# A change to a kernel

A Trainium2 kernel in Tile for eight cores. Each change is traced through the code before it is run; then its result is given, and at the end why.

## The inputs

From the reference program:

~~~python
D_MODEL = 1024
BATCH = 1
SEQ = 512
DEPTH = 2
CHUNK = 64
N_A_LAYERS = DEPTH // 2
N_B_LAYERS = DEPTH - N_A_LAYERS
EPS = 1e-6
RET_HEADS = 4
RET_DK = D_MODEL // RET_HEADS
RET_DV = 2 * RET_DK
RET_QK = RET_HEADS * RET_DK
RET_V = RET_HEADS * RET_DV
RET_IN = 2 * RET_QK + 2 * RET_V
ROPE_BASE = 10000.0
DIFF_HEAD_DIM = 64
DIFF_HEADS = D_MODEL // (2 * DIFF_HEAD_DIM)
DIFF_QK = DIFF_HEADS * 2 * DIFF_HEAD_DIM
DIFF_V = DIFF_HEADS * 2 * DIFF_HEAD_DIM
Q_BLOCK = 128
N_GROUPS = 4
EXPERTS_PER_GROUP = 4
N_EXPERTS = N_GROUPS * EXPERTS_PER_GROUP
TOP_K_IN_GROUP = 2
EXPERT_HIDDEN = D_MODEL
ROUTE_BLOCK = 128
kernel_name = 'yoco_retention_diffattn_hmoe_adaln'
_drawn_inputs = setup_float32
def setup_float32(seed: int = 0) -> dict:
    key = jax.random.key(0)
    ks = jax.random.split(key, 32)
    f32 = jnp.float32
    D = D_MODEL
    def nrm(k, shape, fan_in):
        return jax.random.normal(k, shape, f32) * (fan_in ** -0.5)
    def gain(k, shape):
        return 1.0 + 0.02 * jax.random.normal(k, shape, f32)
    def small(k, shape):
        return 0.01 * jax.random.normal(k, shape, f32)
    return {
        'x': jax.random.normal(ks[0], (BATCH, SEQ, D), f32),
        'c': jax.random.normal(ks[1], (BATCH, D), f32),
        'ada_w': nrm(ks[2], (DEPTH, D, 6 * D), D),
        'ada_b': small(ks[3], (DEPTH, 6 * D)),
        'norm_mix': gain(ks[4], (DEPTH, D)),
        'norm_ffn': gain(ks[5], (DEPTH, D)),
        'ret_w_in': nrm(ks[6], (N_A_LAYERS, D, RET_IN), D),
        'ret_gn': gain(ks[7], (N_A_LAYERS, RET_V)),
        'ret_w_out': nrm(ks[8], (N_A_LAYERS, RET_V, D), RET_V),
        'kv_ada_w': nrm(ks[9], (D, 2 * D), D),
        'kv_ada_b': small(ks[10], (2 * D,)),
        'kv_norm': gain(ks[11], (D,)),
        'kv_w': nrm(ks[12], (D, DIFF_QK + DIFF_V), D),
        'k_norm': gain(ks[13], (DIFF_HEAD_DIM,)),
        'diff_w_q': nrm(ks[14], (N_B_LAYERS, D, DIFF_QK), D),
        'q_norm': gain(ks[15], (N_B_LAYERS, DIFF_HEAD_DIM)),
        'diff_lam': 0.1 * jax.random.normal(ks[16], (N_B_LAYERS, 4, DIFF_HEAD_DIM), f32),
        'diff_subln': gain(ks[17], (N_B_LAYERS, 2 * DIFF_HEAD_DIM)),
        'diff_w_out': nrm(ks[18], (N_B_LAYERS, DIFF_V, D), DIFF_V),
        'moe_w_group': nrm(ks[19], (DEPTH, D, N_GROUPS), D),
        'moe_b_group': small(ks[20], (DEPTH, N_GROUPS)),
        'moe_w_expert': nrm(ks[21], (DEPTH, D, N_EXPERTS), D),
        'moe_b_expert': small(ks[22], (DEPTH, N_EXPERTS)),
        'moe_w1': nrm(ks[23], (DEPTH, N_EXPERTS, D, EXPERT_HIDDEN), D),
        'moe_w3': nrm(ks[24], (DEPTH, N_EXPERTS, D, EXPERT_HIDDEN), D),
        'moe_w2': nrm(ks[25], (DEPTH, N_EXPERTS, EXPERT_HIDDEN, D), EXPERT_HIDDEN),
    }
def setup_float32(seed=0):
    import zlib
    import numpy as np
    out = dict(_drawn_inputs(seed))
    spreads = {}
    factors = {'kv_ada_b': 3.821,
     'kv_norm': 6.432,
     'k_norm': 6.265,
     'q_norm': 8.0,
     'diff_lam': 2.876,
     'diff_subln': 4.726,
     'moe_b_group': 3.62,
     'moe_b_expert': 3.964}
    for name, (base, spread) in spreads.items():
        noise = np.random.default_rng([zlib.crc32(name.encode()), seed]).standard_normal(out[name].shape)
        drawn = base * np.exp(spread * noise) if base else spread * noise
        out[name] = jnp.asarray(drawn.astype(out[name].dtype))
    for name, factor in factors.items():
        out[name] = (out[name] * factor).astype(out[name].dtype)
    return out
def setup_inputs():
    return {k: jnp.asarray(v).astype(jnp.bfloat16) for k, v in setup_float32(0).items()}
~~~

## The kernel

This version passes the check below.

~~~python
import math
import numpy as np
from concourse import mybir
import concourse.bass as bass
from concourse.kernels.custom_comms import mesh
G = [list(range(8))]
F32 = mybir.dt.float32
F16 = mybir.dt.float16
BF = mybir.dt.bfloat16
ALU = mybir.AluOpType
ACT = mybir.ActivationFunctionType
AX = mybir.AxisListType
EPS = 1e-6
D = 1024
T = 512
LI = 0.8 - 0.6 * math.exp(-0.3)
def input_shard_spec():
    return {}
def _tables():
    half = 128
    inv = (np.float32(1.0) / (np.float32(10000.0) ** (np.arange(half, dtype=np.float32) / np.float32(half)))).astype(np.float32)
    ang = (np.arange(T, dtype=np.float32)[None, :] * inv[:, None]).astype(np.float32)
    cos = np.cos(ang.astype(np.float64)).astype(np.float32)
    sin = np.sin(ang.astype(np.float64)).astype(np.float32)
    dec = np.zeros((5, 128, T), np.float64)
    p = np.arange(128)[:, None]
    c = np.arange(T)[None, :]
    for h in range(4):
        lg = np.log1p(-(2.0 ** (-5.0 - h)))
        dec[h] = np.where(c >= p, np.exp(np.maximum(c - p, 0) * lg), 0.0) / 16.0
    return cos, sin, dec.astype(np.float32)
def kernel(tc, ins, outs):
    nc = tc.nc
    cos_np, sin_np, dec_np = _tables()
    cos_d = nc.inline_tensor(cos_np, name="cos_tab")
    sin_d = nc.inline_tensor(sin_np, name="sin_tab")
    dec_d = nc.inline_tensor(dec_np, name="dec_tab")
    id_d = nc.inline_tensor(np.eye(128, dtype=np.float32), name="id_tab")
    blk = np.zeros((128, 128), np.float32)
    blk[:64, :64] = 1
    blk[64:, 64:] = 1
    blk_d = nc.inline_tensor(blk, name="blk_tab")
    tri_d = nc.inline_tensor(np.triu(np.ones((128, 128), np.float32), 1), name="tri_tab")
    io_d = nc.inline_tensor(np.tile(np.arange(1, 513, dtype=np.float32), (128, 1)).astype(np.float16), name="iota_tab")
    ip_d = nc.inline_tensor((np.arange(128)[:, None] + 128 * np.arange(4)[None, :] + 1).astype(np.float32), name="iop_tab")
    sl_np = np.zeros((8, 128, 4), np.float16)
    for r in range(8):
        sl_np[r, :, r // 2] = 1
    sel_d = nc.inline_tensor(sl_np, name="sel_tab")
    pid = nc.sync.partition_id()
    head = (pid >> 1) & 3
    V, S, PE, GP, SY = nc.vector, nc.scalar, nc.tensor, nc.gpsimd, nc.sync
    from contextlib import ExitStack
    es = ExitStack()
    K = es.enter_context(tc.sbuf_pool(name="K", bufs=1))
    DR = es.enter_context(tc.tile_pool(name="DR", bufs=1, space=bass.MemoryType.DRAM))
    def gate(t, dep):
        n = dep.shape[0]
        GP.tensor_copy(t[0:n, 0:8:2, 0:1], dep.unsqueeze(2))
    crow = K.tile([8, 128], BF, name="crow")
    SY.dma_start(out=crow[:], in_=ins["c"][0].rearrange("(k p) -> k p", p=128))
    id32 = K.tile([128, 128], F32, name="id32")
    S.dma_start(out=id32[:], in_=id_d[:, :])
    W = {}
    WN = ["w1a", "w3a", "w1b", "w3b", "w2a", "w2b"]
    def wtile(nm, l):
        W[nm] = K.tile([128, 8, D], BF, name=nm + l, tag=nm)
        return W[nm]
    vh = pid & 1
    def wload(nm, l):
        src = ins["moe_" + nm[:2]]
        t = W[nm][:].rearrange("p k f -> p (k f)").rearrange("p (g f) -> p g f", g=2)
        for gg in range(2):
            e = head + 4 * (gg + (2 if nm[2] == "b" else 0))
            for q in range(2):
                if nm[1] == "2":
                    SY.dma_start(out=t[:, gg, 2048 * q:2048 * q + 2048].rearrange("p (k f) -> p k f", k=2),
                                 in_=src[l, bass.ds(e, 1), bass.ds(vh * 512 + 256 * q, 256), :].rearrange("a (k p) f -> p (a k) f", p=128))
                else:
                    SY.dma_start(out=t[:, gg, 2048 * q:2048 * q + 2048].rearrange("p (k f) -> p k f", k=4),
                                 in_=src[l, bass.ds(e, 1), 512 * q:512 * q + 512, bass.ds(vh * 512, 512)].rearrange("a (k p) f -> p (a k) f", p=128))
    E2 = wtile("w2b", "e")
    E2f = E2[:].rearrange("p k f -> p (k f)")
    wA = E2f[:, 0:2048].rearrange("p (k f) -> p k f", k=8)
    wB0 = E2f[:, 2048:6144].rearrange("p (k f) -> p k f", k=8)
    wo = E2f[:, 6144:8192].rearrange("p (j f) -> p j f", j=2)
    E1 = wtile("w2a", "e")
    E1f = E1[:].rearrange("p k f -> p (k f)")
    wq, wk, wv, wg = (E1f[:, i * 2048:(i + 1) * 2048].rearrange("p (k f) -> p k f", k=8) for i in range(4))
    wB1 = wtile("w3b", "e")
    ada_w, ada_b = ins["ada_w"], ins["ada_b"]
    awv = [ada_w[l].rearrange("(k p) f -> p k f", p=128) for l in range(2)]
    kvav = ins["kv_ada_w"].rearrange("(k p) f -> p k f", p=128)
    SY.dma_start(out=wA, in_=awv[0][:, :, bass.ds(pid * 256, 256)])
    bA = K.tile([2, 128], BF, name="bA")
    SY.dma_start(out=bA[:], in_=ada_b[0:1, bass.ds(pid * 256, 256)].rearrange("a (j p) -> (a j) p", p=128))
    xs = K.tile([128, 4, D], BF, name="xs", tag="hk")
    S.dma_start(out=xs[:], in_=ins["x"][0].rearrange("(c q) d -> q c d", q=128))
    nmr = K.tile([8, 128], BF, name="nmr")
    S.dma_start(out=nmr[:], in_=ins["norm_mix"][0].rearrange("(k p) -> k p", p=128))
    win = ins["ret_w_in"][0].rearrange("(k p) f -> p k f", p=128)
    SY.dma_start(out=wq, in_=win[:, :, bass.ds(head * 256, 256)])
    SY.dma_start(out=wk, in_=win[:, :, bass.ds(head * 256 + 1024, 256)])
    T0cm = tc.sbuf_pool(name="T0", bufs=1)
    R = T0cm.__enter__()
    E3 = K.tile([128, 8, T], F32, name="E3", tag="rbx")
    cos, sin, dec = E3[:, 4, :], E3[:, 5, :], E3[:, 6, :]
    SY.dma_start(out=cos, in_=cos_d[:, :])
    SY.dma_start(out=sin, in_=sin_d[:, :])
    SY.dma_start(out=wv, in_=win[:, :, bass.ds(pid * 256 + 2048, 256)])
    xo16 = R.tile([64, D], BF, name="xo16", tag="yT")
    for c in range(4):
        SY.dma_start(out=xo16[c * 16:(c + 1) * 16, :], in_=ins["x"][0, bass.ds(pid * 16 + c * 128, 16), :])
    id16 = K.tile([128, 128], F16, name="id16")
    V.tensor_copy(id16[:], id32[:])
    one1 = K.tile([1, 128], F32, name="one1")
    V.memset(one1[:], 1.0)
    mh = K.tile([128, 1], F32, name="mh")
    V.memset(mh[:], -0.5)
    epsc = K.tile([128, 1], F32, name="epsc")
    V.memset(epsc[:], EPS)
    ones32 = K.tile([128, 1], F32, name="ones32")
    V.memset(ones32[:], 1.0)
    onesb = K.tile([128, 128], BF, name="onesb")
    V.memset(onesb[:], 1.0)
    def rsq(t, n):
        V.tensor_scalar(t, t, 1.0 / n, EPS, ALU.mult, ALU.add)
        GP.tensor_tensor(t, t, mh[0:t.shape[0], :].to_broadcast(list(t.shape)), ALU.pow)
    xcur = K.tile([64, D], F32, name="xcur")
    I16 = mybir.dt.int16
    pouti = K.tile([128, 4, 1026], I16, name="pout")
    pout = pouti[:].bitcast(F16)
    def a2a(dst, src):
        mesh.tile_mesh_alltoall_device(tc, dst, src, "R (S p) c f -> S (c p) R f", sizes=dict(c=4, p=16), replica_groups=G)
    def ag(dst, src):
        mesh.tile_mesh_allgather_device(tc, dst, src, "R (c p) f -> S (R p) c f", sizes=dict(c=4, p=16), replica_groups=G)
    cT = K.tile([128, 8, 2], F16, name="cT")
    x16 = K.tile([128, 4, D], F16, name="x16", tag="x16")
    hT = K.tile([128, 8, T], F16, name="hT", tag="hT")
    colA = K.tile([128, 16], F32, name="colA")
    nmT = K.tile([128, 8], F32, name="nmT")
    a1 = K.tile([128, 8], F32, name="a1")
    ada0 = DR.tile([8, 4, 128], F32, name="ada0")
    ada1 = DR.tile([8, 8, 128], F32, name="ada1")
    def ada(AP, wt, bt, nb, tg):
        pa = AP.tile([128, nb, 2], F32, name="pa", tag=tg)
        for j in range(nb):
            for k in range(8):
                PE.matmul(pa[:, j, :], wt[:, k, j * 128:(j + 1) * 128], cT[:, k, :], start=(k == 0), stop=(k == 7))
        ac = K.tile([128, nb], F32, name="ac%d" % nb)
        V.tensor_reduce(ac[:], pa[:], AX.X, ALU.add)
        pr = AP.tile([nb, 128], F32, name="pr", tag=tg)
        PE.transpose(pr[:], ac[:], id32[:])
        rw = R.tile([nb, 128], F32, name="rw%d" % nb)
        V.tensor_tensor(rw[:], pr[:], bt[:], ALU.add)
        return rw
    with tc.psum_pool(name="AP", bufs=1) as AP:
        ca = R.tile([8, 128], F32, name="ca")
        S.activation(ca[:], crow[:], ACT.Silu)
        pc = AP.tile([128, 8], F32, name="pc", tag="pc")
        PE.transpose(pc[:], ca[:], id32[0:8, 0:8])
        V.tensor_copy(cT[:, :, 0], pc[:])
        V.tensor_tensor(cT[:, :, 1], pc[:], cT[:, :, 0], ALU.subtract)
        rA = ada(AP, wA, bA, 2, "pa")
        gA = R.tile([16, 128], F32, name="gA")
        mesh.tile_mesh_allgather_device(tc, gA[:], rA[:], "R j f -> S (R j) f", replica_groups=G)
        nm32 = R.tile([8, 128], F32, name="nm32")
        V.tensor_copy(nm32[:], nmr[:])
        pn = AP.tile([128, 8], F32, name="pn", tag="pc")
        PE.transpose(pn[:], nm32[:], id32[0:8, 0:8])
        V.tensor_copy(nmT[:], pn[:])
        ss = K.tile([128, 4], F32, name="ss")
        for c in range(4):
            jk = R.tile([128, D], F32, name="jk", tag=("sT", "o2")[c % 2])
            if c % 2:
                S.activation(jk[:], xs[:, c, :], ACT.Square, accum_out=ss[:, c:c + 1])
            else:
                V.tensor_tensor(jk[:], xs[:, c, :], xs[:, c, :], ALU.mult)
                V.tensor_reduce(ss[:, c:c + 1], jk[:], AX.X, ALU.add)
        rsq(ss[:], D)
        for c in range(4):
            if c % 2:
                S.activation(x16[:, c, :], xs[:, c, :], ACT.Copy, scale=ss[:, c:c + 1])
            else:
                V.tensor_scalar(x16[:, c, :], xs[:, c, :], ss[:, c:c + 1], None, ALU.mult)
        pts = []
        for k in range(8):
            if k % 2 == 0:
                pt2 = AP.tile([128, 2, T], F16, name="pt%d" % k)
            for c in range(4):
                PE.transpose(pt2[:, k % 2, c * 128:(c + 1) * 128], x16[:, c, k * 128:(k + 1) * 128], id16[:])
            pts.append(pt2[:, k % 2, :])
        pg = AP.tile([128, 16], F32, name="pg", tag="pc")
        PE.transpose(pg[:], gA[:], id32[0:16, 0:16])
        V.tensor_copy(colA[:], pg[:])
        V.tensor_scalar(a1[:], colA[:, 8:16], 1.0, None, ALU.add)
        V.tensor_tensor(a1[:], a1[:], nmT[:], ALU.mult)
        for k in range(8):
            if k % 2:
                S.activation(hT[:, k, :], pts[k], ACT.Identity, scale=a1[:, k:k + 1], bias=colA[:, k:k + 1])
            else:
                V.tensor_scalar(hT[:, k, :], pts[k], a1[:, k:k + 1], colA[:, k:k + 1], ALU.mult, ALU.add)
        V.tensor_copy(xcur[:], xo16[:])
    rows = {}
    def load_row(l, n):
        i = ["g1", "sh2", "sc2", "g2"].index(n)
        t = K.tile([64, D], F32, name="%s_%d" % (n, l), tag=n[0] if n[0] == "g" else n)
        if l == 0:
            SY.dma_start(out=t[:].rearrange("q (r f) -> q r f", r=2),
                         in_=ada0[2 * i:2 * i + 2, :, :].rearrange("r j f -> r (j f)").partition_broadcast(64))
        else:
            s0 = b = (i + 2) * 8
            while b < s0 + 8:
                r, j = divmod(b, 6)
                n_ = min(6 - j, s0 + 8 - b)
                SY.dma_start(out=t[:, (b - s0) * 128:(b - s0 + n_) * 128],
                             in_=ada1[r, j:j + n_, :].rearrange("j f -> (j f)").partition_broadcast(64))
                b += n_
        rows[(n, l)] = t
        if n == "sc2":
            nf = K.tile([64, D], BF, name="nf%d" % l, tag="nf")
            SY.dma_start(out=nf[:], in_=ins["norm_ffn"][l].partition_broadcast(64))
            GP.tensor_tensor(t[:], t[:], nf[:], ALU.mult)
            GP.tensor_tensor(t[:], t[:], nf[:], ALU.add)
    GP.tensor_copy(wg[0:16, 0, 0:4], gA[:, 0:4])
    SY.dma_start(out=wg, in_=win[:, :, bass.ds(pid * 256 + 4096, 256)])
    SY.dma_start(out=dec, in_=dec_d[bass.ds(head, 1), :, :].rearrange("a p f -> (a p) f"))
    SY.dma_start(out=wB0, in_=awv[0][:, :, bass.ds(pid * 512 + 2048, 512)])
    SY.dma_start(out=wo, in_=ins["ret_w_out"][0, bass.ds(pid * 256, 256), :].rearrange("(j p) f -> p j f", p=128))
    bB0 = K.tile([4, 128], BF, name="bB0")
    bB1 = K.tile([8, 128], BF, name="bB1")
    SY.dma_start(out=bB0[:], in_=ada_b[0:1, bass.ds(pid * 512 + 2048, 512)].rearrange("a (j p) -> (a j) p", p=128))
    gnr = K.tile([2, 128], BF, name="gnr")
    SY.dma_start(out=gnr[:], in_=ins["ret_gn"][0:1, bass.ds(pid * 256, 256)].rearrange("a (j p) -> (a j) p", p=128))
    SY.dma_start(out=wB1[:, :, 0:768], in_=awv[1][:, :, bass.ds(pid * 768, 768)])
    SY.dma_start(out=wB1[:, :, 768:1024], in_=kvav[:, :, bass.ds(pid * 256, 256)])
    SY.dma_start(out=bB1[0:6, :], in_=ada_b[1:2, bass.ds(pid * 768, 768)].rearrange("a (j p) -> (a j) p", p=128))
    SY.dma_start(out=bB1[6:8, :], in_=ins["kv_ada_b"][bass.ds(pid * 256, 256)].rearrange("(j p) -> j p", p=128))
    for nm in ("w1a", "w3a", "w1b"):
        t = wtile(nm, "0")
        gate(t, gA[:, 0:4])
        wload(nm, 0)
    RC = {}
    def router_consts():
        for l in range(2):
            wr = K.tile([128, 8, 20], BF, name="wr%d" % l)
            SY.dma_start(out=wr[:, :, 0:4], in_=ins["moe_w_group"][l].rearrange("(k p) f -> p k f", p=128))
            SY.dma_start(out=wr[:, :, 4:20], in_=ins["moe_w_expert"][l].rearrange("(k p) f -> p k f", p=128))
            br = K.tile([1, 20], BF, name="br%d" % l)
            SY.dma_start(out=br[:, 0:4], in_=ins["moe_b_group"][l:l + 1, :])
            SY.dma_start(out=br[:, 4:20], in_=ins["moe_b_expert"][l:l + 1, :])
            wr32 = K.tile([128, 8, 20], F32, name="wr32%d" % l)
            GP.tensor_copy(wr32[:], wr[:])
            br32 = K.tile([1, 20], F32, name="br32%d" % l)
            GP.tensor_copy(br32[:], br[:])
            RC[l] = (wr32, br32)
        tri = K.tile([128, 128], F32, name="tri32", tag="adT")
        SY.dma_start(out=tri[:], in_=tri_d[:, :])
        trib = K.tile([128, 128], BF, name="trib")
        GP.tensor_copy(trib[:], tri[:])
        iot = K.tile([128, T], F16, name="iot")
        SY.dma_start(out=iot[:], in_=io_d[:, :])
        iop = K.tile([128, 4], F32, name="iop")
        SY.dma_start(out=iop[:], in_=ip_d[:, :])
        sel = K.tile([128, 4], F16, name="sel")
        SY.dma_start(out=sel[:], in_=sel_d[bass.ds(pid, 1), :, :].rearrange("a p f -> (a p) f"))
        RC["c"] = (trib, iot, iop, sel)
    with tc.psum_pool(name="RP", bufs=2) as RP:
        gn32 = R.tile([2, 128], F32, name="gn32")
        V.tensor_copy(gn32[:], gnr[:])
        pgn = RP.tile([128, 2], F32, name="pgn", tag="ss")
        PE.transpose(pgn[:], gn32[:], id32[0:2, 0:2])
        gnT = K.tile([128, 2], F32, name="gnT")
        V.tensor_copy(gnT[:], pgn[:])
        qk = {}
        for nm, w in (("q", wq), ("k", wk)):
            ps = []
            for j in range(2):
                p = RP.tile([128, T], F32, name="p%d" % j, tag="p%d" % j)
                for k in range(8):
                    PE.matmul(p[:], w[:, k, j * 128:(j + 1) * 128], hT[:, k, :], start=(k == 0), stop=(k == 7))
                ps.append(p)
            r = R.tile([128, 2, T], F16, name=nm + "r")
            t1, t2, t3, t4 = (E3[:, i, :] for i in range(4))
            V.tensor_tensor(t1, ps[0][:], cos, ALU.mult)
            V.tensor_tensor(t2, ps[1][:], sin, ALU.mult)
            GP.tensor_tensor(r[:, 0, :], t1, t2, ALU.subtract)
            V.tensor_tensor(t3, ps[1][:], cos, ALU.mult)
            V.tensor_tensor(t4, ps[0][:], sin, ALU.mult)
            GP.tensor_tensor(r[:, 1, :], t3, t4, ALU.add)
            qk[nm] = r
        v16 = R.tile([128, 4, 256], F16, name="v16")
        for c in range(4):
            p = RP.tile([128, 256], F32, name="pv", tag="p%d" % (c % 2))
            for k in range(8):
                PE.matmul(p[:], hT[:, k, c * 128:(c + 1) * 128], wv[:, k, :], start=(k == 0), stop=(k == 7))
            S.copy(v16[:, c, :], p[:])
        rB0 = ada(RP, wB0, bB0, 4, "ss")
        mesh.tile_mesh_allgather_device(tc, ada0[:], rB0[:], "R j f -> S R j f", replica_groups=G)
        gs = R.tile([128, 2, T], F16, name="gs")
        for j in range(2):
            p = RP.tile([128, T], F32, name="pgt", tag="p%d" % j)
            for k in range(8):
                PE.matmul(p[:], wg[:, k, j * 128:(j + 1) * 128], hT[:, k, :], start=(k == 0), stop=(k == 7))
            S.activation(gs[:, j, :], p[:], ACT.Silu)
        sT = R.tile([128, 4, T], F16, name="sT")
        for m in range(4):
            n = T - 128 * m
            p = RP.tile([128, T], F32, name="psc", tag="p2")
            for j in range(2):
                PE.matmul(p[:, 0:n], qk["k"][:, j, m * 128:(m + 1) * 128], qk["q"][:, j, m * 128:T], start=(j == 0), stop=(j == 1))
            V.tensor_tensor(sT[:, m, 0:n], p[:, 0:n], dec[:, 0:n], ALU.mult)
        rB1 = ada(RP, wB1, bB1, 8, "ss")
        mesh.tile_mesh_allgather_device(tc, ada1[:], rB1[:], "R j f -> S R j f", replica_groups=G)
        yT = R.tile([128, 2, T], F16, name="yT")
        o2 = R.tile([128, 2, T], F32, name="o2")
        for j in range(2):
            p = RP.tile([128, T], F32, name="po", tag="p%d" % j)
            for m in range(4):
                PE.matmul(p[:, m * 128:T], v16[:, m, j * 128:(j + 1) * 128], sT[:, m, 0:T - 128 * m], start=(m == 0), stop=(m == 3))
            S.activation(o2[:, j, :], p[:], ACT.Square)
            V.scalar_tensor_tensor(yT[:, j, :], p[:], gnT[:, j:j + 1], gs[:, j, :], ALU.mult, ALU.mult)
        for c in range(4):
            for hf in range(2):
                p = RP.tile([128, T], F32, name="pw", tag="p%d" % hf)
                for j in range(2):
                    PE.matmul(p[:], yT[:, j, c * 128:(c + 1) * 128], wo[:, j, hf * 512:(hf + 1) * 512], start=(j == 0), stop=(j == 1))
                if hf == 0:
                    V.tensor_copy(pout[:, c, 0:512], p[:])
                else:
                    S.copy(pout[:, c, 512:1024], p[:])
        pss = RP.tile([128, 4], F32, name="pss", tag="ss")
        for c in range(4):
            for j in range(2):
                PE.matmul(pss[:, c:c + 1], o2[:, j, c * 128:(c + 1) * 128], ones32[:], start=(j == 0), stop=(j == 1))
        V.tensor_copy(pouti[:, :, 1024:1026].bitcast(F32), pss[:].rearrange("p (c o) -> p c o", o=1))
        rbi = K.tile([64, 8, 1026], I16, name="rb", tag="rbx")
        rb = rbi[:].bitcast(F16)
        a2a(rbi[:], pouti[:])
        for n in ("g1", "sh2", "sc2"):
            load_row(0, n)
        router_consts()
        L1 = l1_prep(nc, ins, K, RP, SY, V, S, PE, GP, ada1, id32, pid, blk_d)
        gate(wtile("w3b", "0"), rb[:, 0, 0:4])
        wload("w3b", 0)
        sq = K.tile([64, 8], F32, name="sq")
        V.tensor_copy(sq[:].rearrange("p (r o) -> p r o", o=1), rbi[:, :, 1024:1026].bitcast(F32))
        s4 = K.tile([64, 4], F32, name="s4")
        V.tensor_reduce(s4[:], sq[:].rearrange("p (h t) -> p h t", t=2), AX.X, ALU.add)
        rsq(s4[:], 512)
        dg = K.tile([64, 4, 64], F16, name="dg")
        for h in range(4):
            V.tensor_scalar(dg[:, h, :], id16[0:64, 0:64], s4[:, h:h + 1], None, ALU.mult)
        for hf in range(2):
            p = RP.tile([64, T], F32, name="pz", tag="p%d" % hf)
            for r in range(8):
                PE.matmul(p[:], dg[:, r // 2, :], rb[:, r, hf * 512:(hf + 1) * 512], start=(r == 0), stop=(r == 7))
            sl = slice(hf * 512, (hf + 1) * 512)
            t1 = R.tile([64, T], F32, name="tz", tag=("qr", "kr")[hf])
            V.tensor_tensor(t1[:], p[:], rows[("g1", 0)][:, sl], ALU.mult)
            V.tensor_tensor(xcur[:, sl], xcur[:, sl], t1[:], ALU.add)
    T0cm.__exit__(None, None, None)
    load_row(0, "g2")
    def after_h0(dep):
        gate(wtile("w2a", "0"), dep)
        wload("w2a", 0)
    def after_w0(dep):
        gate(wtile("w2b", "0"), dep)
        wload("w2b", 0)
    def after_h1(dep):
        gate(wtile("w2b", "1"), dep)
        wload("w2b", 1)
    env = dict(locals())
    moe(env, 0)
    wtile("w2b", "o")
    wo = W["w2b"]
    gate(wo, env["r1"][:, 0, 0:4])
    for q in range(4):
        SY.dma_start(out=wo[:, 2 * q:2 * q + 2, :], in_=ins["diff_w_out"][0, 256 * q:256 * q + 256, :].rearrange("(k p) f -> p k f", p=128))
    wq, wk, wv, mc, qn32, blk, mk, on, sub, nlam = L1
    with tc.sbuf_pool(name="T1", bufs=1) as R, tc.psum_pool(name="QP", bufs=2) as RP:
        ss = K.tile([64, 1], F32, name="ss1")
        jk = K.tile([64, D], F32, name="jk1", tag="g")
        S.activation(jk[:], xcur[:], ACT.Square, accum_out=ss[:])
        rsq(ss[:], D)
        xn = R.tile([64, D], F16, name="xn1")
        V.tensor_scalar(xn[:], xcur[:], ss[:], None, ALU.mult)
        x16 = K.tile([128, 4, D], F16, name="x16b", tag="x16")
        ag(x16[:], xn[:])
        for n in ("g1", "sh2", "sc2"):
            load_row(1, n)
        for nm in ("w1a", "w3a", "w1b", "w3b"):
            t = wtile(nm, "1")
            gate(t, x16[:, 0, 0:4])
            wload(nm, 1)
        hT = K.tile([128, 8, T], F16, name="hT1", tag="hT")
        hk = K.tile([128, 8, T], F16, name="hk", tag="hk")
        for k in range(8):
            pt = RP.tile([128, T], F16, name="pt1", tag="p%d" % (k % 2))
            for c in range(4):
                PE.transpose(pt[:, c * 128:(c + 1) * 128], x16[:, c, k * 128:(k + 1) * 128], id16[:])
            S.activation(hk[:, k, :], pt[:], ACT.Identity, scale=mc[:, 2, k:k + 1], bias=mc[:, 3, k:k + 1])
            V.tensor_scalar(hT[:, k, :], pt[:], mc[:, 0, k:k + 1], mc[:, 1, k:k + 1], ALU.mult, ALU.add)
        qkT = {}
        for i, (nm, w, h) in enumerate((("q", wq, hT), ("k", wk, hk))):
            p = RP.tile([128, T], F32, name="pq", tag="p0")
            for k in range(8):
                PE.matmul(p[:], w[:, k, :], h[:, k, :], start=(k == 0), stop=(k == 7))
            q2 = R.tile([128, T], F32, name="q2", tag="q2", bufs=2)
            S.activation(q2[:], p[:], ACT.Square)
            p2 = RP.tile([128, T], F32, name="pq2", tag="p1")
            PE.matmul(p2[:], blk[:], q2[:], start=True, stop=True)
            rq = R.tile([128, T], F32, name="rq", tag="rq", bufs=2)
            S.activation(rq[:], p2[:], ACT.Ln, scale=1.0 / 64, bias=epsc[:])
            S.activation(rq[:], rq[:], ACT.Exp, scale=-0.5)
            o = R.tile([128, T], F16, name=nm + "T")
            V.scalar_tensor_tensor(o[:], p[:], qn32[:, i:i + 1], rq[:], ALU.mult, ALU.mult)
            qkT[nm] = o
        v16 = R.tile([128, 4, 128], F16, name="v1")
        for c in range(4):
            p = RP.tile([128, 128], F32, name="pv1", tag="p0")
            for k in range(8):
                PE.matmul(p[:], hk[:, k, c * 128:(c + 1) * 128], wv[:, k, :], start=(k == 0), stop=(k == 7))
            S.copy(v16[:, c, :], p[:])
        y16 = R.tile([128, 4, 128], F16, name="y16")
        for i in range(4):
            n = 128 * (i + 1)
            es_, iv = [], []
            for t in range(2):
                p = RP.tile([128, T], F32, name="psx", tag="p%d" % (2 + t))
                pl = slice(64 * t, 64 * t + 64)
                PE.matmul(p[:, 0:n], qkT["q"][pl, i * 128:(i + 1) * 128], qkT["k"][pl, 0:n], start=True, stop=False)
                PE.matmul(p[:, 0:n], mk[:], on[:, T - n:T], start=False, stop=True)
                mx = R.tile([128, 1], F32, name="mx", tag="mx", bufs=4)
                V.tensor_reduce(mx[:], p[:, 0:n], AX.X, ALU.max, negate=True)
                e = R.tile([128, T], F16, name="e", tag="e", bufs=4)
                sm = R.tile([128, 1], F32, name="sm", tag="sm", bufs=4)
                S.activation(e[:, 0:n], p[:, 0:n], ACT.Exp, bias=mx[:], accum_out=sm[:])
                V.reciprocal(sm[:], sm[:])
                es_.append(e)
                iv.append(sm)
            V.tensor_tensor(iv[1][:], iv[1][:], nlam[:], ALU.mult)
            V.tensor_scalar(es_[1][:, 0:n], es_[1][:, 0:n], iv[1][:], None, ALU.mult)
            a = R.tile([128, T], F16, name="a", tag="a", bufs=2)
            V.scalar_tensor_tensor(a[:, 0:n], es_[0][:, 0:n], iv[0][:], es_[1][:, 0:n], ALU.mult, ALU.add)
            pt = RP.tile([128, T], F16, name="pta", tag="p0")
            for j in range(i + 1):
                PE.transpose(pt[:, j * 128:(j + 1) * 128], a[:, j * 128:(j + 1) * 128], id16[:])
            aT = R.tile([128, T], F16, name="aT", tag="aT", bufs=2)
            S.copy(aT[:, 0:n], pt[:, 0:n])
            po = RP.tile([128, 128], F32, name="po1", tag="p1")
            for j in range(i + 1):
                PE.matmul(po[:], aT[:, j * 128:(j + 1) * 128], v16[:, j, :], start=(j == 0), stop=(j == i))
            so = R.tile([128, 1], F32, name="so", tag="so", bufs=2)
            jo = R.tile([128, 128], F32, name="jo", tag="jo", bufs=2)
            S.activation(jo[:], po[:], ACT.Square, accum_out=so[:])
            V.tensor_scalar(so[:], so[:], 1.0 / 128, EPS, ALU.mult, ALU.add)
            GP.tensor_tensor(so[:], so[:], mh[:], ALU.pow)
            V.tensor_scalar(so[:], so[:], 1.0 - LI, None, ALU.mult)
            V.scalar_tensor_tensor(y16[:, i, :], po[:], so[:], sub[:], ALU.mult, ALU.mult)
        yb = K.tile([64, 8, 128], F16, name="yb", tag="rbx")
        a2a(yb[:], y16[:])
        gate(wtile("w2a", "1"), yb[:, 0, 0:4])
        wload("w2a", 1)
        yT = R.tile([128, 8, 64], F16, name="yT1")
        pt = RP.tile([128, 8, 64], F16, name="pty", tag="p0")
        for r in range(8):
            PE.transpose(pt[:, r, :], yb[:, r, :], id16[0:64, 0:64])
        S.copy(yT[:], pt[:])
        for hf in range(2):
            p = RP.tile([64, T], F32, name="pz1", tag="p%d" % hf)
            for r in range(8):
                PE.matmul(p[:], yT[:, r, :], wo[:, r, hf * 512:(hf + 1) * 512], start=(r == 0), stop=(r == 7))
            sl = slice(hf * 512, (hf + 1) * 512)
            t1 = R.tile([64, T], F32, name="tz1", tag="q2", bufs=2)
            V.tensor_tensor(t1[:], p[:], rows[("g1", 1)][:, sl], ALU.mult)
            V.tensor_tensor(xcur[:, sl], xcur[:, sl], t1[:], ALU.add)
        load_row(1, "g2")
    moe(env, 1)
    ob = K.tile([64, D], BF, name="ob", tag="sh2")
    V.tensor_copy(ob[:], xcur[:])
    og = K.tile([128, 4, D], BF, name="og", tag="x16")
    ag(og[:], ob[:])
    SY.dma_start(out=outs[0][0].rearrange("(c q) d -> q c d", q=128), in_=og[:])
    es.close()
def l1_prep(nc, ins, K, RP, SY, V, S, PE, GP, ada1, id32, pid, blk_d):
    wq = K.tile([128, 8, 128], BF, name="wq1")
    wk = K.tile([128, 8, 128], BF, name="wk1")
    wv = K.tile([128, 8, 128], BF, name="wv1")
    adT = K.tile([64, 128], F32, name="adT", tag="adT")
    SY.dma_start(out=adT[:], in_=ada1[:].rearrange("r j f -> (r j) f"))
    nr = K.tile([16, 128], BF, name="nr")
    SY.dma_start(out=nr[0:8, :], in_=ins["norm_mix"][1].rearrange("(k p) -> k p", p=128))
    SY.dma_start(out=nr[8:16, :], in_=ins["kv_norm"].rearrange("(k p) -> k p", p=128))
    qn = K.tile([128, 2], BF, name="qn")
    for hf in range(2):
        SY.dma_start(out=qn[hf * 64:(hf + 1) * 64, 0:1], in_=ins["q_norm"][0].rearrange("(p o) -> p o", o=1))
        SY.dma_start(out=qn[hf * 64:(hf + 1) * 64, 1:2], in_=ins["k_norm"].rearrange("(p o) -> p o", o=1))
    blk = K.tile([128, 128], F32, name="blk")
    SY.dma_start(out=blk[:], in_=blk_d[:, :])
    lamt = K.tile([128, 4, 64], BF, name="lamt")
    SY.dma_start(out=lamt[:], in_=ins["diff_lam"][0].partition_broadcast(128))
    sub = K.tile([128, 128], BF, name="sub")
    SY.dma_start(out=sub[:], in_=ins["diff_subln"][0].partition_broadcast(128))
    kvw = ins["kv_w"].rearrange("(k p) f -> p k f", p=128)
    SY.dma_start(out=wq[:], in_=ins["diff_w_q"][0].rearrange("(k p) f -> p k f", p=128)[:, :, bass.ds(pid * 128, 128)])
    SY.dma_start(out=wk[:], in_=kvw[:, :, bass.ds(pid * 128, 128)])
    SY.dma_start(out=wv[:], in_=kvw[:, :, bass.ds(pid * 128 + 1024, 128)])
    mk = K.tile([1, 128], BF, name="mk")
    GP.memset(mk[:], 0.0)
    GP.memset(mk[:, 0:64], -1e30)
    on = K.tile([1, T], BF, name="on")
    GP.memset(on[:], 0.0)
    GP.memset(on[:, T - 64:T], 1.0)
    def post():
        adc = K.tile([128, 8, 8], F32, name="adc")
        p = RP.tile([128, 64], F32, name="pad", tag="ss")
        PE.transpose(p[:], adT[:], id32[0:64, 0:64])
        V.tensor_copy(adc[:].rearrange("p r j -> p (r j)"), p[:])
        nr32 = K.tile([16, 128], F32, name="nr32")
        V.tensor_copy(nr32[:], nr[:])
        p = RP.tile([128, 16], F32, name="pnr", tag="ss")
        PE.transpose(p[:], nr32[:], id32[0:16, 0:16])
        nrc = K.tile([128, 16], F32, name="nrc")
        V.tensor_copy(nrc[:], p[:])
        for k in range(8):
            r, j = divmod(8 + k, 6)
            V.tensor_scalar(mc[:, 0, k:k + 1], adc[:, r, j:1 + j], 1.0, nrc[:, k:k + 1], ALU.add, ALU.mult)
            r, j = divmod(k, 6)
            V.tensor_copy(mc[:, 1, k:k + 1], adc[:, r, j:1 + j])
            r, j = divmod(8 + k, 2)
            V.tensor_scalar(mc[:, 2, k:k + 1], adc[:, r, 6 + j:7 + j], 1.0, nrc[:, 8 + k:9 + k], ALU.add, ALU.mult)
            r, j = divmod(k, 2)
            V.tensor_copy(mc[:, 3, k:k + 1], adc[:, r, 6 + j:7 + j])
        V.tensor_scalar(qn32[:, 0:1], qn[:, 0:1], 0.125, None, ALU.mult)
        V.tensor_copy(qn32[:, 1:2], qn[:, 1:2])
        lp = K.tile([128, 2, 64], F32, name="lp")
        V.tensor_tensor(lp[:], lamt[:, 0:4:2, :], lamt[:, 1:4:2, :], ALU.mult)
        ls = K.tile([128, 2], F32, name="ls")
        V.tensor_reduce(ls[:], lp[:], AX.X, ALU.add)
        S.activation(ls[:], ls[:], ACT.Exp)
        V.tensor_tensor(nlam[:], ls[:, 1:2], ls[:, 0:1], ALU.subtract)
        V.tensor_scalar(nlam[:], nlam[:], -LI, None, ALU.add)
    mc = K.tile([128, 4, 8], F32, name="mc")
    qn32 = K.tile([128, 2], F32, name="qn32")
    nlam = K.tile([128, 1], F32, name="nlam")
    post()
    return wq, wk, wv, mc, qn32, blk, mk, on, sub, nlam
def moe(env, l):
    (tc, nc, ins, K, W, rows, RC, xcur, id32, id16, onesb, one1, rsq, ag, a2a, pout, V, S, PE, GP, SY) = (
        env[n] for n in "tc nc ins K W rows RC xcur id32 id16 onesb one1 rsq ag a2a pout V S PE GP SY".split())
    sh2, a2, g2 = (rows[(n, l)] for n in ("sh2", "sc2", "g2"))
    wr32, br32 = RC[l]
    trib, iot, iop, sel = RC["c"]
    I32 = mybir.dt.int32
    ET = mybir.EngineType
    with tc.sbuf_pool(name="M%d" % l, bufs=1) as M, tc.psum_pool(name="MP%d" % l, bufs=1) as MP:
        pm = [MP.tile([128, T], F32, name="pm%d" % i) for i in range(2)]
        ss = K.tile([64, 1], F32, name="ssm%d" % l)
        h32 = M.tile([64, D], F32, name="h32")
        S.activation(h32[:], xcur[:], ACT.Square, accum_out=ss[:])
        rsq(ss[:], D)
        V.scalar_tensor_tensor(h32[:], xcur[:], ss[:], a2[:], ALU.mult, ALU.mult)
        V.tensor_tensor(h32[:], h32[:], sh2[:], ALU.add)
        hw = M.tile([64, D], F16, name="hw")
        S.copy(hw[:], h32[:])
        hall = K.tile([128, 4, D], F16, name="hall%d" % l, tag="x16")
        ag(hall[:], hw[:])
        env["after_h%d" % l](hall[:, 0, 0:4])
        pt = pm[0][:].rearrange("p (k t) -> p k t", k=8)
        for k in range(8):
            PE.transpose(pt[:, k, :], h32[:, k * 128:(k + 1) * 128], id32[0:64, 0:64])
        hT32 = M.tile([128, 8, 64], F32, name="hT32", tag="sa", bufs=2)
        V.tensor_copy(hT32[:], pt)
        pl = pm[1][0:64, 0:20]
        for k in range(8):
            PE.matmul(pl, hT32[:, k, :], wr32[:, k, :], start=(k == 0), stop=False)
        PE.matmul(pl, one1[:, 0:64], br32[:], start=False, stop=True)
        lg = M.tile([64, 20], F32, name="lg")
        V.tensor_copy(lg[:], pl)
        gm = M.tile([64, 1], F32, name="gm")
        V.tensor_reduce(gm[:], lg[:, 0:4], AX.X, ALU.max, negate=True)
        ge = M.tile([64, 4], F32, name="ge")
        gs = M.tile([64, 1], F32, name="gs")
        S.activation(ge[:], lg[:, 0:4], ACT.Exp, bias=gm[:], accum_out=gs[:])
        mk = M.tile([64, 4], F32, name="mk")
        V.tensor_scalar(mk[:], lg[:, 0:4], gm[:], 0.0, ALU.add, ALU.is_ge)
        V.tensor_scalar(mk[:], mk[:], -1.0, 1e30, ALU.add, ALU.mult)
        em = M.tile([64, 16], F32, name="em")
        V.tensor_tensor(em[:].rearrange("p (g e) -> p g e", e=4), lg[:, 4:20].rearrange("p (g e) -> p g e", e=4),
                        mk[:].unsqueeze(2).to_broadcast([64, 4, 4]), ALU.add)
        m8 = M.tile([64, 8], F32, name="m8")
        V.max(m8[:], em[:])
        w12 = M.tile([64, 2], F32, name="w12")
        V.tensor_tensor(w12[:, 1:2], m8[:, 1:2], m8[:, 0:1], ALU.subtract)
        S.activation(w12[:, 1:2], w12[:, 1:2], ACT.Exp)
        dn = M.tile([64, 1], F32, name="dn")
        V.tensor_scalar(dn[:], w12[:, 1:2], 1.0, gs[:], ALU.add, ALU.mult)
        V.reciprocal(w12[:, 0:1], dn[:])
        V.tensor_tensor(w12[:, 1:2], w12[:, 1:2], w12[:, 0:1], ALU.mult)
        W1 = M.tile([64, 16], F32, name="W1")
        V.tensor_scalar(W1[:], em[:], m8[:, 1:2], w12[:, 1:2], ALU.is_equal, ALU.mult)
        W0 = M.tile([64, 16], F32, name="W0")
        V.tensor_scalar(W0[:], em[:], m8[:, 0:1], w12[:, 0:1], ALU.is_equal, ALU.mult)
        wt = M.tile([64, 16], F16, name="wt")
        V.tensor_tensor(wt[:], W0[:], W1[:], ALU.add)
        wall = M.tile([128, 4, 16], F16, name="wall")
        ag(wall[:], wt[:])
        if l == 0:
            env["after_w0"](wall[:, 0, 0:4])
        sbp = [MP.tile([128, 2 * T], F32, name="sb%d" % i) for i in range(3)]
        for i in range(3):
            V.memset(sbp[i][:], 0.0)
        sb = [sbp[i // 2][:, (i % 2) * T:(i % 2) * T + T] for i in range(6)]
        ws = M.tile([128, 4, 4, 4], F16, name="ws")
        V.tensor_tensor(ws[:], wall[:].rearrange("p c (g e) -> p c g e", e=4), sel[:].unsqueeze(1).unsqueeze(1).to_broadcast([128, 4, 4, 4]), ALU.mult)
        w4 = M.tile([128, 4, 4], F32, name="w4")
        V.tensor_reduce(w4[:], ws[:], AX.X, ALU.add)
        mb = M.tile([128, 4, 4], BF, name="mb")
        V.tensor_scalar(mb[:], w4[:], 0.0, None, ALU.is_gt)
        pos = pm[0][:, 0:16].rearrange("p (c e) -> p c e", e=4)
        cnt = pm[1][:, 0:4]
        for c in range(4):
            PE.matmul(cnt, onesb[:], mb[:, c, :], start=(c == 0), stop=(c == 3))
        ci = M.tile([1, 8], I32, name="ci")
        V.tensor_scalar(ci[:, 0:4], cnt[0:1, :], 1.0, None, ALU.max)
        PE.matmul(pos, trib[:], mb[:], start=True, stop=False)
        for c in range(3):
            PE.matmul(pos[:, c + 1:4, :], onesb[:], mb[:, c:c + 1, :].to_broadcast([128, 3 - c, 4]), start=False, stop=(c == 2))
        s1 = M.tile([128, 4, 2], F32, name="s1")
        s1b = M.tile([128, 4, 2], F32, name="s1b")
        V.scalar_tensor_tensor(s1[:], pos[:, :, 1:4:2], 1.0, mb[:, :, 1:4:2], ALU.add, ALU.mult)
        V.scalar_tensor_tensor(s1b[:], pos[:, :, 0:4:2], -512.0, mb[:, :, 0:4:2], ALU.add, ALU.mult)
        V.tensor_tensor(s1[:], s1[:], s1b[:], ALU.subtract)
        P = M.tile([128, 4, 2, T], BF, name="P", tag="P")
        for sp in range(2):
            for c in range(4):
                V.tensor_scalar(P[:, c, sp, :], iot[:], s1[:, c, sp:sp + 1], None, ALU.is_equal)
        c4 = M.tile([128, 4], F32, name="c4")
        V.tensor_copy(c4[:], cnt)
        nA = M.tile([128, 1], F32, name="nA")
        Bb = M.tile([128, 4], F32, name="Bb")
        GP.tensor_tensor(nA[:], c4[:, 0:1], c4[:, 1:2], ALU.add)
        GP.tensor_copy(Bb[:, 0:1], c4[:, 0:1])
        GP.tensor_tensor(Bb[:, 2:3], nA[:], c4[:, 2:3], ALU.add)
        GP.tensor_scalar(Bb[:, 1:4:2], Bb[:, 0:4:2], 1.0, None, ALU.add)
        GP.tensor_scalar(ci[:, 4:6], c4[0:1, 0:4:2], -1.0, 512.0, ALU.mult, ALU.add)
        GP.tensor_copy(ci[:, 6:7], nA[0:1, :])
        cs = M.tile([128, 4, 4], F32, name="cs")
        bcB = Bb[:].unsqueeze(1).to_broadcast([128, 4, 4])
        V.tensor_tensor(cs[:, :, 0:4:2], bcB[:, :, 0:4:2], pos[:, :, 0:4:2], ALU.subtract)
        V.tensor_tensor(cs[:, :, 1:4:2], bcB[:, :, 1:4:2], pos[:, :, 1:4:2], ALU.add)
        V.tensor_tensor(cs[:], cs[:], mb[:], ALU.mult)
        s16 = M.tile([128, 2, 4], F16, name="s16")
        with nc.allow_low_precision(reason="one nonzero term; exact in fp16"):
            V.tensor_reduce(s16[:, 0, :], cs[:], AX.X, ALU.add)
            V.tensor_reduce(s16[:, 1, :], w4[:], AX.X, ALU.add)
        why = "clamped to the range when written"
        srs = []
        def vload(eng, a, b, lo):
            _, v = nc.values_load_multi_w_load_instructions(ci[0:1, a:b], engines=(eng,), min_val=lo, max_val=512, skip_runtime_bounds_check_because=why)
            return v
        def widths(i):
            rgs = vload(ET.PE, i, i + 2, 1)
            for j in (i, i + 1):
                sr = PE.shape_register(j)
                PE.move_shape([sr], [[(1 if j % 2 else -1, rgs[j - i])]])
                srs.append(sr)
        def wv(nm, g):
            t = W[nm + "ab"[g // 2]][:].rearrange("p k f -> p (k f)").rearrange("p (g f) -> p g f", g=2)[:, g % 2, :]
            return t.rearrange("p (k f) -> p k f", f=D if nm == "w2" else 512)
        for i in (0, 2):
            (full,) = vload(ET.Pool, i, i + 1, 1)
            with tc.If(full > 511):
                for n in ("w1", "w3", "w2"):
                    GP.tensor_copy(wv(n, i + 1), wv(n, i))
        def side(ap, g):
            return (ap[..., 0:512] if g % 2 else ap[..., 511::-1]).shape_from_register(srs[g])
        yE = K.tile([128, 2, 8 * T], F16, name="yE%d" % l, tag="rbx")
        yT = yE[:, 0, :].rearrange("p (k t) -> p k t", k=4)
        ysl = yE[:, 1, :].rearrange("p (h s d) -> p h s d", h=2, s=4)
        xA = K.tile([128, 8, T], BF, name="xT%d" % l, tag="hk")
        xB = env["pouti"][:].rearrange("p c f -> p (c f)")[:, 0:4096].bitcast(BF).rearrange("p (k t) -> p k t", k=8)
        xT = [xA[:], xB]
        xlo = [yE[:, i, :].bitcast(BF).rearrange("p (k t) -> p k t", k=8) for i in range(2)]
        for sp in range(2):
            widths(2 * sp)
            for k in range(8):
                p = sb[(8 * sp + k) % 6]
                for g in (2 * sp, 2 * sp + 1):
                    for c in range(4):
                        PE.matmul(side(p, g), hall[:, c, k * 128:(k + 1) * 128], side(P[:, c, sp, :], g), start=(c == 0), stop=(c == 3))
                if k % 2 or l == 0:
                    S.copy(xT[sp][:, k, :], p)
                else:
                    V.tensor_copy(xT[sp][:, k, :], p)
                if l == 0:
                    V.tensor_tensor(xlo[sp][:, k, :], p, xT[sp][:, k, :], ALU.subtract)
        for i in range(2):
            for c in range(4):
                PE.matmul(pm[i][:, c * 128:(c + 1) * 128], s16[:, i, c:c + 1].to_broadcast([128, 128]), id16[:], start=True, stop=True)
        hid = K.tile([128, 4, 2, T], BF, name="hid%d" % l, tag="hT")
        PT = M.tile([128, 4, T], F16, name="PT")
        wbc = M.tile([128, T], F32, name="wbc", tag="hw")
        S.copy(wbc[:], pm[1][:])
        for sp in range(2):
            for m in range(4):
                st = sp * 4 + m
                pa, pb = sb[(2 * st) % 6], sb[(2 * st + 1) % 6]
                for wn, p in (("w1", pa), ("w3", pb)):
                    for g in (2 * sp, 2 * sp + 1):
                        w = wv(wn, g)
                        xs = [xT[sp], xlo[sp]] if l == 0 else [xT[sp]]
                        for k in range(8):
                            for xi, xx in enumerate(xs):
                                PE.matmul(side(p, g), w[:, k, m * 128:(m + 1) * 128], side(xx[:, k, :], g),
                                          start=(k == 0 and xi == 0), stop=(k == 7 and xi == len(xs) - 1))
                sa = M.tile([128, T], F32, name="sa", tag="sa", bufs=2)
                S.activation(sa[:], pa, ACT.Silu)
                V.tensor_tensor(hid[:, m, sp, :], sa[:], pb, ALU.mult)
                if sp == 1:
                    V.scalar_tensor_tensor(PT[:, m, :], pm[0][:], iop[:, m:m + 1], wbc[:], ALU.is_equal, ALU.mult)
        offs = {}
        for nm, E in (("V", ET.DVE), ("S", ET.Activation)):
            offs[nm] = vload(E, 4, 7, 0)
        def down(hf):
            for m in range(4):
                for sp in range(2):
                    p = sbp[(2 * m + sp) % 2]
                    for g in (2 * sp, 2 * sp + 1):
                        w = wv("w2", g)
                        mm = 4 * hf + m
                        o = p[:, 512:1024] if g % 2 else p[:, 511::-1]
                        for k in range(4):
                            PE.matmul(o.shape_from_register(srs[g]), w[:, k, mm * 128:(mm + 1) * 128], side(hid[:, k, sp, :], g), start=(k == 0), stop=(k == 3))
                    of = offs["VS"[m % 2]]
                    dst = yT[:, m, bass.ds(of[2], 512)] if sp else yT[:, m, 0:512]
                    src = p[:, bass.ds(of[sp], 512)]
                    if m % 2:
                        S.copy(dst, src)
                    else:
                        V.tensor_copy(dst, src)
        def tr(hf):
            for st in range(4):
                p = pm[st // 2][:].bitcast(F16).rearrange("p (s f) -> p s f", s=2)
                for m in range(4):
                    PE.transpose(p[:, st % 2, m * 128:(m + 1) * 128], yT[:, m, st * 128:(st + 1) * 128], id16[:])
                if st == 1:
                    V.tensor_copy(ysl[:, hf, 0:2, :], p)
                elif st == 3:
                    S.copy(ysl[:, hf, 2:4, :], p)
        def comb(hf):
            for c in range(4):
                p = sb[4 + c % 2]
                for st in range(4):
                    PE.matmul(p, PT[:, st, c * 128:(c + 1) * 128], ysl[:, hf, st, :], start=(st == 0), stop=(st == 3))
                if c % 2:
                    S.copy(pout[:, c, hf * 512:hf * 512 + 512], p)
                else:
                    V.tensor_copy(pout[:, c, hf * 512:hf * 512 + 512], p)
        down(0)
        tr(0)
        down(1)
        comb(0)
        tr(1)
        r0 = K.tile([64, 8, T], F16, name="r0%d" % l, tag="hk")
        a2a(r0[:], pout[:, :, 0:512])
        comb(1)
        r1 = K.tile([64, 8, T], F16, name="r1%d" % l, tag="hT")
        a2a(r1[:], pout[:, :, 512:1024])
        env["r1"] = r1
        for hf, rr in ((0, r0), (1, r1)):
            p = sb[hf][0:64, :]
            for r in range(8):
                PE.matmul(p, id16[0:64, 0:64], rr[:, r, :], start=(r == 0), stop=(r == 7))
            sl = slice(hf * 512, (hf + 1) * 512)
            t1 = M.tile([64, T], F32, name="tzz", tag="sa", bufs=2)
            V.tensor_tensor(t1[:], p, g2[:, sl], ALU.mult)
            V.tensor_tensor(xcur[:, sl], xcur[:, sl], t1[:], ALU.add)
~~~

## The check

Each version is built for the chip and then run in the instruction-level simulator with its race detector on. The run must end, and the outputs must be finite and agree with the reference within bounds. A version can fail by a data race, a semaphore race, a deadlock, NaN or inf, wrong values, a read of memory that it has not written, or a refusal by the build. The simulator fills memory that was never written with NaN and refuses most reads of bytes that still belong to an earlier tile. Tile gives a tile its slot at its first write; tiles of one tag take their slots in the order in which the code first writes them, while other ready work may be reordered; a deadlock over slots is found when the kernel is built. The race detector takes semaphore waits and drains, with what follows from them, as order. Queue order serves between TensorE's matmuls and transposes, except in the row-tile case below; on another engine it does not order a compute instruction's write after an earlier compute instruction's read, whatever the distance. It also counts as data races, when nothing orders them, two engines on one PSUM bank and 32-partition quadrant, reads included; two matmuls from different row tiles of one tiling mode into one bank and quadrant; and two Pool instructions in which different Q7 cores both read or both write the same 16 partitions, the cores being counted from each operand's start partition. A wait on an engine's compute instruction covers its earlier compute instructions. Most reads of SBUF or PSUM bytes last written under another tensor's name are refused, padding included.

## Change 1, to the kernel above

~~~diff
--- before.py
+++ after.py
@@ -608,10 +608,11 @@
         ag(wall[:], wt[:])
         if l == 0:
             env["after_w0"](wall[:, 0, 0:4])
-        sbp = [MP.tile([128, 2 * T], F32, name="sb%d" % i) for i in range(3)]
-        for i in range(3):
-            V.memset(sbp[i][:], 0.0)
-        sb = [sbp[i // 2][:, (i % 2) * T:(i % 2) * T + T] for i in range(6)]
+        UPcm = tc.psum_pool(name="MU%d" % l, bufs=1)
+        UP = UPcm.__enter__()
+        sb = [UP.tile([128, T], F32, name="sb%d" % i)[:] for i in range(6)]
+        for i in range(6):
+            V.memset(sb[i], 0.0)
         ws = M.tile([128, 4, 4, 4], F16, name="ws")
         V.tensor_tensor(ws[:], wall[:].rearrange("p c (g e) -> p c g e", e=4), sel[:].unsqueeze(1).unsqueeze(1).to_broadcast([128, 4, 4, 4]), ALU.mult)
         w4 = M.tile([128, 4, 4], F32, name="w4")
@@ -723,6 +724,11 @@
         offs = {}
         for nm, E in (("V", ET.DVE), ("S", ET.Activation)):
             offs[nm] = vload(E, 4, 7, 0)
+        UPcm.__exit__(None, None, None)
+        DPcm = tc.psum_pool(name="MD%d" % l, bufs=1, reuse_waits="tile")
+        DP = DPcm.__enter__()
+        sbp = [DP.tile([128, 2 * T], F32, name="sd%d" % i) for i in range(2)]
+        sc = [DP.tile([128, T], F32, name="sc%d" % i)[:] for i in range(2)]
         def down(hf):
             for m in range(4):
                 for sp in range(2):
@@ -751,7 +757,7 @@
                     S.copy(ysl[:, hf, 2:4, :], p)
         def comb(hf):
             for c in range(4):
-                p = sb[4 + c % 2]
+                p = sc[c % 2]
                 for st in range(4):
                     PE.matmul(p, PT[:, st, c * 128:(c + 1) * 128], ysl[:, hf, st, :], start=(st == 0), stop=(st == 3))
                 if c % 2:
@@ -770,10 +776,11 @@
         a2a(r1[:], pout[:, :, 512:1024])
         env["r1"] = r1
         for hf, rr in ((0, r0), (1, r1)):
-            p = sb[hf][0:64, :]
+            p = sc[hf][0:64, :]
             for r in range(8):
                 PE.matmul(p, id16[0:64, 0:64], rr[:, r, :], start=(r == 0), stop=(r == 7))
             sl = slice(hf * 512, (hf + 1) * 512)
             t1 = M.tile([64, T], F32, name="tzz", tag="sa", bufs=2)
             V.tensor_tensor(t1[:], p, g2[:, sl], ALU.mult)
             V.tensor_tensor(xcur[:, sl], xcur[:, sl], t1[:], ALU.add)
+        DPcm.__exit__(None, None, None)
~~~

### Trace

1. The diff, hunk by hunk.
 - Hunk 1: three two-bank tiles `sbp` in `MP` become six one-bank tiles `sb0`..`sb5` in a new PSUM pool `MU{l}`, each zeroed by `V.memset(sb[i], 0.0)`.
 - Hunk 2: after the offset loads, `UPcm.__exit__` closes that pool. A pool `MD{l}` opens with `reuse_waits="tile"` and holds `sd0`, `sd1` ([128, 1024] F32) and `sc0`, `sc1` ([128, 512] F32).
 - Hunk 3: `comb` takes `sc[c % 2]` instead of `sb[4 + c % 2]`.
 - Hunk 4: the final reduction takes `sc[hf]` instead of `sb[hf]`, and `DPcm` is closed.
 - `down` keeps its text, `p = sbp[(2 * m + sp) % 2]`, but `sbp` is now the new pair.

2. Space. A bank holds 2 KiB per partition, which is 512 F32. `MP` holds `pm0` and `pm1`, two banks, and `MU` holds six, making eight. After `MU` closes, `MD` needs 2 + 2 + 1 + 1 = 6, again eight. The `with` statement closes `M` and `MP` after `DPcm.__exit__`, so the nesting is last in, first out. Space closes.

3. Gather phase on the new `sb`. For sp = 0, k = 0, `p = sb[0]`; for sp = 0, k = 6, `sb[0]` again; for sp = 1, k = 7, index 15 % 6 = 3. `side(p, g)` writes columns 0 up to cnt[g]-1 for odd g, and 511 downwards for even g, with `shape_from_register`. The read is all 512 columns: `S.copy(xT[sp][:, k, :], p)`. Are the columns between the two runs written? Yes: `V.memset(sb[i], 0.0)` wrote all 512 of each of the six tiles under the same names. Slicing an AP `[128, 512]` with `[..., 511::-1]` gives the same shape as the old slice did.

4. Up phase. For st = 0 the tiles are `sb[0]` and `sb[1]`; for st = 3, `sb[0]` and `sb[1]`; for st = 7, indices 14 % 6 = 2 and 15 % 6 = 3. The reads `S.activation(sa[:], pa, ACT.Silu)` and `V.tensor_tensor(hid..., sa[:], pb, ...)` cover all 512 columns. The bytes outside the two runs come from the memset or an earlier write to the same tile, so this phase closes as well.

5. Operands. `sc` and `sd` are F32 in PSUM, written by TensorE and read by VectorE or ScalarE. No GpSimd access is added. `V.memset` on F32 PSUM is a 4-byte write. The Trainium skill's PSUM page allows these. Each matmul output here stays within 512 columns: `p[:, 512:1024]` is the second bank of `sd`, and `p[:, 511::-1]` is the first.

6. `sc` in `comb`. `PE.matmul(p, PT[:, st, c * 128:(c + 1) * 128], ysl[:, hf, st, :], start=(st == 0), ...)` writes [128, 512] with no shape register, so the copy to `pout` reads only columns written under `sc`. In the final loop, `sc[hf][0:64, :]` is written in full over 64 partitions and read over those 64. Both close.

7. `sd` in `down`. Which lines write it? A search of the new code finds no memset on `sd`. The only writer is `PE.matmul(o.shape_from_register(srs[g]), ..., side(hid[:, k, sp, :], g), ...)` with `o = p[:, 512:1024] if g % 2 else p[:, 511::-1]`. The widths come from `ci[:, 0:4]`, that is max(cnt, 1).

 First trip, m = 0, sp = 0: `p = sd0`. Group 0 writes columns 512-c0..511 and group 1 writes 512..511+c1. The written run is c0 + c1 columns.

8. Which bytes are read back? `src = p[:, bass.ds(of[sp], 512)]`, with `of[0]` from `ci[:, 4:6] = -c4 + 512`, so the start is 512 - c0. The read covers 512-c0..1023-c0. Columns 512+c1..1023-c0 lie inside the read and outside the write whenever c0 + c1 < 512.

9. Could c0 + c1 reach 512? The router masks every group but the maximal one (`mk`, `1e30`) and keeps the top two experts of it. `sel` picks column `r // 2` in each group, so the four counts on a core belong to one expert in each of four groups. A token adds to at most one of them, so c0 + c1 + c2 + c3 ≤ 512, and it adds only when that expert is among the two chosen of four. With random routing weights the expected total is about 256 and c0 + c1 about 128. For c0 = c1 = 64 the write covers columns 448..575 and the read 448..959, leaving 384 columns unwritten under `sd0`. Equality would need every one of the 512 tokens to choose this one expert in groups 0 and 1; two experts are picked per token, and all cores would have to meet it in both layers.

10. Does a zero or an older value cover those columns? The banks of `sd0` were part of `MU` or never belonged to `sd`. Their last writer was a `V.memset` or a matmul under an `sb` name. The old code zeroed `sbp[0]` and `sbp[1]` under the names that `down` read, and aliased `sb[0..3]` onto them, so its gap held finite bytes of the same tensor. The split removes both facts. The gap therefore holds bytes of an earlier tile, and the check refuses such a read.

11. Does a matmul with `start=True` fill the gap? The Trainium skill's PSUM page says `first_mm` clears the written bits of the bank and not the data, and only the described elements are written. The gap stays. The later trip m = 0, sp = 1 uses `sd1` with c2 and c3 and `of[1] = 512 - c2`: the same shape of gap. Trips m = 1..3 reuse the same two tiles with the same widths, so none fills it beforehand.

12. Reuse waits. `sd0` gets its slot at the first matmul of `down(0)`, after the `sb` readers of the up phase. What exactly `reuse_waits="tile"` waits for is not in the printed lines, so an ordering fault there cannot be shown. The drains of `sb` by `S.activation` and `V.tensor_tensor` precede in the dataflow, since `hid` feeds the down matmuls.

13. Weighing. Space, gather, up, `comb` and the final sum close. The read of `src` in `down(0)` of layer 0, first trip, takes in columns that nobody wrote under `sd0`, on every schedule for any realistic routing. It comes before any value could be compared. An unknown effect of the reuse option ranks below it. The forecast is a refused read of another tile's bytes, at the VectorE copy for m = 0, sp = 0.

Verdict before the run: it reads memory that it has not written, or goes out of bounds (chance of passing: 4 in 100).

### Result

The version read memory that it had not written, or went out of bounds.

~~~text
concourse.bass_interp.WorkerFailure: Worker process crashed during simulation: 1 (exit code 1), 2 (exit code 1), 3 (exit code 1), 4 (exit code 1), 5 (exit code 1), 6 (exit code 1), 7 (exit code 1), 8 (exit code 1)
Worker 1 raised RuntimeError: Attempt to read data for psum tensor sd0_1711 (id: 52) accessed memory that's potentially conflicting with
- sb1_881 (line 613, id: 47)
(The other workers' errors are in this exception's `raised`, and on stderr.)
~~~

## Trying a fix

Steps 7 to 10 found it: `sd0_1711` (id 52) is read by `down` past its matmul columns, from 512 + c1 on, in a bank last held by `sb1_881` (id 47, tile of line 613). The repair tried here writes both `sd` tiles whole before `down`.

~~~diff
--- before.py
+++ after.py
@@ -729,4 +729,6 @@
         DP = DPcm.__enter__()
         sbp = [DP.tile([128, 2 * T], F32, name="sd%d" % i) for i in range(2)]
+        for i in range(2):
+            V.memset(sbp[i][:], 0.0)
         sc = [DP.tile([128, T], F32, name="sc%d" % i)[:] for i in range(2)]
         def down(hf):
~~~

The memsets give all 1024 columns of `sd0` and `sd1` finite bytes under their own names, as the passing kernel had; later gaps keep zeros or older sums, which `PT` multiplies by zero. `sc` is written whole before each read. Space stays at eight banks. The memsets now write banks that VectorE and ScalarE read and TensorE wrote in the up phase, so a weak `reuse_waits="tile"` could surface as a race; that is the main remaining risk. Chance of passing: 84 in 100.

The patched version passed the check.

The run confirms that with both memsets the build, the refused read and the race check are clean; it was not run on a chip. The patch satisfies the check by giving every column that `down` reads a write under its own name, and keeps the two pools. By the code it only quiets the check: the columns that it fills are overwritten or multiplied by zero, so the outputs do not depend on them while the bytes there are finite. It adds two VectorE writes per layer. The forecast's "which `PT` multiplies by zero" holds only for surplus columns from `sd1`; those from `sd0` are overwritten by the sp = 1 copy. `sc` needs no memset.

## Why change 1 failed

The case turns on the check's rule that bytes last written under another tensor's name may as a rule not be read. Before the change, `V.memset(sbp[i][:], 0.0)` had zeroed the very tiles that `down` reads.

On a chip the stale bytes would be finite. For sp = 0 the surplus columns are overwritten by the sp = 1 copy at `of[2]`; those beyond c0 + c1 + c2 + c3 meet a `PT` row matching no token, hence zero. From the code, only the checker objects (not run).

The trace in hindsight. The forecast was right, though the message does not name the copy. Steps 7 to 10 decided it.

Step 9's last sentence is loose: a token has one group, so "groups 0 and 1" can only mean one or the other. Equality would not save the run either: with c0 + c1 = 512 the counts c2 and c3 are 0, and `sd1` has the gap.

Step 12 is false in its last sentence: the matmuls into `sd0` read only `hid[:, k, 0, :]`, filled at st = 0 to 3, while `sb1`, which `sd0` overlaps, was last read at st = 6 for `hid[:, 2, 1, :]`. So `hid` does not order that read before them.

The failing run left the doubt of step 12 open. The patched version passed with `reuse_waits="tile"` in place, so no race showed there, but its first write of `sd0` and `sd1` is a VectorE memset, no longer a matmul. The order that the option gives a matmul as first writer of `sd` was not tested by a complete run.

To carry over. When a tile whose later writes cover only part of what is read, here through a register-held width, is moved to a new name, check that whatever filled the rest, here a memset, moves with it, because a fixed-width read still covers it.
